# A change to a kernel

A Trainium2 kernel in raw Bass. Each change is traced through the code before it is run; then its result is given, and at the end why.

## The inputs

From the reference program:

~~~python
D_MODEL = 1024
BATCH = 1
SEQ = 512
DEPTH = 1
HEAD_DIM = 64
A_HEADS = D_MODEL // 128
B_HEADS = D_MODEL // 256
C_HEADS = D_MODEL // 256
A_DIM = A_HEADS * HEAD_DIM
B_DIM = B_HEADS * HEAD_DIM
C_DIM = C_HEADS * HEAD_DIM
D_MIX = A_DIM + B_DIM + C_DIM
IN_SPLITS = (A_DIM, A_DIM, A_DIM, A_HEADS, 2 * B_DIM, B_DIM, B_HEADS, B_HEADS, B_DIM, C_DIM, C_DIM, C_DIM, C_DIM)
IN_WIDTH = 3 * A_DIM + A_HEADS + 4 * B_DIM + 2 * B_HEADS + 4 * C_DIM
Q_BLOCK = 128
MLSTM_CHUNK = 64
HGRN_CHUNK = 16
MLSTM_CONV = 4
FFN_CONV = 3
D_FF = ((8 * D_MODEL // 3 + 255) // 256) * 256
EPS = 1e-6
ROPE_THETA = 10000.0
NORM_EPS = 1e-6
DIFF_HEADS = 4
DIFF_HEAD_DIM = 64
DIFF_V_DIM = 2 * DIFF_HEAD_DIM
DIFF_WIDTH = DIFF_HEADS * DIFF_V_DIM
DIFF_QK_COLS = DIFF_HEADS * 2 * DIFF_HEAD_DIM
MLA_HEADS = 4
MLA_NOPE = 128
MLA_ROPE = 64
MLA_V = 128
MLA_Q_RANK = 384
MLA_KV_RANK = 256
MLA_WIDTH = MLA_HEADS * MLA_V
IN_COLS = sum(SPLIT_SIZES)
_drawn_inputs = setup_inputs
def setup_inputs(seed=0):
    out = dict(first_inputs(seed))
    for name, value in second_inputs(seed + 1).items():
        if name != "x":
            out[name + "_2"] = value
    return out
def setup_inputs(seed=0):
    import zlib
    import numpy as np
    out = dict(_drawn_inputs(seed))
    spreads = {}
    factors = {'a_q_g': 5.184,
     'a_k_g': 5.099,
     'out_g': 4.174,
     'norm_ffn_g': 4.647,
     'ffn_conv_b': 4.396,
     'norm_in_2': 3.403,
     'diff_lambda_q1_2': 43.584,
     'diff_lambda_q2_2': 8.0,
     'diff_lambda_k2_2': 8.0,
     'diff_subln_2': 22.538,
     'mla_q_norm_2': 8.0,
     'mla_kv_norm_2': 8.0,
     'diff_lambda_k1_2': 8.0}
    for name, (base, spread) in spreads.items():
        noise = np.random.default_rng([zlib.crc32(name.encode()), seed]).standard_normal(out[name].shape)
        drawn = base * np.exp(spread * noise) if base else spread * noise
        out[name] = __import__('jax').numpy.asarray(drawn.astype(out[name].dtype))
    for name, factor in factors.items():
        out[name] = (out[name] * factor).astype(out[name].dtype)
    return out
~~~

## The kernel

This version passes the check below. Parts that the changes do not touch are left out, as marked.

~~~python
from contextlib import ExitStack
import numpy as np
import concourse.bass as bass
from concourse import mybir
F32 = mybir.dt.float32
F32R = mybir.dt.float32r
BF16 = mybir.dt.bfloat16
I32 = mybir.dt.int32
ACT = mybir.ActivationFunctionType
ALU = mybir.AluOpType
AX = mybir.AxisListType
P = 128
T = 512
NB = T // P
D = 1024
KD = D // P
HD = 64
AH, BH, CH = 8, 4, 4
# ... lines 19 to 48 left out
NCC = sum(n for _, n in CCOL.values())
# ... lines 50 to 53 left out
        at, n = CCOL[name]
# ... lines 55 to 71 left out
def two_blocks(nc, xt_d, w_in_d, b_in_d, w_gate_d, w_out_d, w_up_d, w_down_d, pos_d, w_in2_d, lam_d, w_uq_d, w_ukv_d,
               w_pd_d, w_pm_d, w_out2_d, g_fin_d, par_d, con_d, out_d):
    ctx = ExitStack()
    with ctx:
        base = 1152
        def sb(name, shape, dt, kib):
            return nc.alloc_sbuf_tensor_at(name, shape, dt, offset=base + int(round(kib * KIB)))
# ... lines 79 to 84 left out
        act_step, dve_step = (sem(n) for n in ("act_step", "dve_step"))
# ... lines 86 to 90 left out
        gate_ln, gate_m, gate_rows, gate_cols, negC_ready = (
            sem(n) for n in ("gate_ln", "gate_m", "gate_rows", "gate_cols", "negC_ready"))
        hg_a, hg_a_used, hg_q, hg_att_s, hg_kdT_mm, hg_kdT_s = (
            sem(n) for n in ("hg_a", "hg_a_used", "hg_q", "hg_att_s", "hg_kdT_mm", "hg_kdT_s"))
        hg_kd, hg_cross_mm, hg_sc, hg_u_mm, hg_u_s, hg_scan, hg_rep_mm, hg_dm, hg_in_mm, hg_o_mm, hg_n, hg_done = (
            sem(n) for n in ("hg_kd", "hg_cross_mm", "hg_sc", "hg_u_mm", "hg_u_s", "hg_scan", "hg_rep_mm", "hg_dm", "hg_in_mm", "hg_o_mm", "hg_n", "hg_done"))
        nrm_sq, nrm_mm, nrm_rs, nrm_done, qk_done = (sem(n) for n in ("nrm_sq", "nrm_mm", "nrm_rs", "nrm_done", "qk_done"))
        conv_b, qkB_ready, ml_m_mm, ml_w, ml_e, ml_s_mm, ml_p, ml_o_mm, ml_o_s = (
            sem(n) for n in ("conv_b", "qkB_ready", "ml_m_mm", "ml_w", "ml_e", "ml_s_mm", "ml_p", "ml_o_mm", "ml_o_s"))
# ... lines 100 to 112 left out
        lat_sq, lat_rs, lat_t, lat_hi, lat_lo = (sem(n) for n in ("lat_sq", "lat_rs", "lat_t", "lat_hi", "lat_lo"))
# ... lines 114 to 127 left out
        con = sb("con", [P, NCC], F32, 96)
        par = sb("par", [P, NPC], F32, 100.25)
        small = sb("small", [P, 296], F32, 101.25)
        selb = sb("selb", [P, 8], BF16, 102.4375)
        identb = sb("identb", [P, P], BF16, 102.5)
        maskb = sb("maskb", [P, P], BF16, 102.75)
        M = 104
# ... lines 135 to 148 left out
        qkB = sb("qkB", [P, 4, T], F32, M + 60.25)
# ... lines 150 to 156 left out
        bias_t = sb("bias_t", [P, 1024], F32, M + 96.75)
        gz = sb("gz", [96, T], F32, M + 100.75)
        g1 = sb("g1", [96, T], F32, M + 102.75)
        g2 = sb("g2", [96, T], F32, M + 104.75)
# ... lines 161 to 167 stand in the diff
        Dm = [sb(f"Dm{i}", [P, NB, P], F32, M + (80.75, 82.75, 86.75, 6)[i]) for i in range(4)]
        attS = sb("attS", [P, T], F32, M + 84.75)
        PM = [sb(f"PM{i}", [P, 1280], F32, M + 5 * i) for i in range(2)]
        Oh = sb("Oh", [P, NB, HD + 1], F32, M + 12)
        onB = sb("onB", [P, NB, BH, HD], F32, M + 14)
        sqB = sb("sqB", [P, NB, BH, HD], F32, M + 18)
        Pf = [sb(f"Pf{i}", [P, T], F32, M + (52, 54, 66, 68)[i]) for i in range(4)]
        PTs = [sb(f"PTs{i}", [P, T], F32, M + 56 + 2 * i) for i in range(2)]
        on = sb("on", [P, AH, HD], F32, M + 60)
# ... lines 177 to 209 left out
        qn = sb("qn", [P, 4, T], F32, M + 26)
        kn = sb("kn", [P, 4, T], F32, M + 34)
        mv = sb("mv", [P, NB, T], F32, M + 42)
        qr = sb("qr", [P, 2, T], F32, M + 108)
# ... lines 214 to 230 left out
        bank = [ctx.enter_context(nc.psum_tensor(f"bank{i}", [P, T], F32)) for i in range(6)]
# ... lines 232 to 247 left out
        colB = sm(32)
# ... lines 249 to 275 left out
        tiles = []
        tile_at = {}
        last_use = {}
        def tile(name, of=None):
# ... lines 280 to 293 left out
        order = []
        def stage(*s):
            order.append(s)
# ... lines 297 to 309 left out
        for kind, at in (("a_q", OFF_AQ), ("a_k", OFF_AK), ("a_v", OFF_AV)):
            for i in range(2):
                in_chunk(f"{kind}{i}", at + 256 * i)
        def in_tile(kind, i, of):
            if (kind, i) in tile_at:
                last_use[chunk_of[of]] = tile_at[kind, i]
            else:
                tile((kind, i), of)
            stage(kind, i)
        begun = {}
        def begin(kind, i, until):
            if (kind, i) not in begun:
                tile((kind, i))
            stage("begin", kind, i, begun.get((kind, i), 0), until)
            begun[kind, i] = until
# ... lines 325 to 328 left out
        def first_half(kind, i, of):
            begin(kind, i, 1 if kind in ("c_i", "b_v", "a_v") else KD // 2)
        def two_halves(kind, i, of, between=(), after=()):
# ... lines 332 to 380 left out
        for kind, i, of in (("c_i", 0, "c_i"), ("c_i", 1, "c_i"), ("b_qk", 0, "b_qk0"), ("b_qk", 1, "b_qk0"),
# ... lines 382 to 386 left out
            in_tile(kind, i, of)
# ... lines 388 to 391 left out
                stage("conv", 0)
            if (kind, i) == ("c_g", 0):
                stage("conv", 1)
        each("hg_keys", 1, 2)
# ... lines 396 to 408 stand in the diff
        in_tile("b_o", 1, "b_o")
        stage("conv", 3)
        first_half("b_v", 0, "b_v")
        each("hg_u", 0, 1)
        stage("conv_act")
        stage("hg_in", 0)
        each("hg_scan", 0, 1)
        in_tile("b_v", 0, "b_v")
        first_half("b_v", 1, "b_v")
        stage("hg_o", 0)
# ... lines 419 to 464 stand in the diff
            chunk(f"wo_a{half}", k_out[:, 0:4, 512 * half:512 * half + 512])
        fox = [(qb, h) for qb in range(NB) for h in range(AH)]
        def attention(name, heads, norm, fill_at):
            n = NB * heads
            for u in range(n + 8):
# ... lines 470 to 482 left out
                for late, kind in enumerate(steps, 4 if name == "fox" else 3):
                    qb = (u - late) // heads
                    if (u - late) % heads == heads - 1 and 0 <= qb < NB:
                        if kind == norm:
                            tile((norm, qb))
                        stage(kind, qb)
                for f in fill_at.get(u, []):
                    if f[0] in no_tile:
                        stage(*f)
                    elif len(f) == 3 and isinstance(f[2], int):
                        begin(*f)
                    elif len(f) == 3:
                        in_tile(*f)
# ... lines 496 to 507 stand in the diff
            14: [("wo_b", 2, 4)], 15: wo_b(2),
            16: [("wo_b", 3, 2)], 18: [("wo_b", 3, 4)], 19: wo_b(3), 20: [("wo_b", 4, 2)], 22: [("wo_b", 4, 4)], 23: wo_b(4),
            24: [("wo_b", 5, 2), ("w_later", WO_A)], 25: [("lo", 2)], 27: [("lo", 2)], 28: [("wo_b", 5, 4)], 30: wo_b(5), 32: [("w_later", WO_A + 1)], 33: [("lo", 2)], 34: [("wo_b", 6, 2), ("lo", 2)], 35: [("wo_b", 6, 4)],
            36: wo_b(6) + [("wo_b", 7, 2), ("wo_b", 7, 4)], 37: wo_b(7), 39: [("hold_lo", False)]})
        begin("wo_a", 0, 1)
        begin("wo_a", 1, 1)
        for j in range(KD):
            if j < 2:
                begin("wo_a", j, 2)
# ... lines 517 to 556 left out
        for kind, at in (("dq", OFF_DQ), ("dk", OFF_DK)):
# ... lines 558 to 562 left out
        for kind, at in (("dv", OFF_DV), ("dg", OFF_DG)):
# ... lines 564 to 605 left out
        def rest_of(kind, i):
            of = {"kr": "cq1", "qn": "uqn", "qr": "uqr", "kn": "ukv", "mv": "ukv"}.get(kind, f"{kind}{i // 2}")
            return (kind, i, LAT_OF[i] if kind == "lat" else of)
        def steps_of(*names):
            for name in names:
                for k in range(1, KD):
                    yield (*name, k)
                yield rest_of(*name)
        gates = steps_of(*(("dg", i) for i in range(4)), ("gd", 0), ("gd", 1))
        fill = {}
        for u, n in enumerate((6, 4, 4, 4, 4, 4, 6, 8, 2, 2, 2, 2, 0, 0, 0, 0)):
            fill[u] = [next(gates) for _ in range(n)]
# ... lines 618 to 626 stand in the diff
        in_tile("mg", 0, "mg0")
        in_tile("mv", 2, "ukv")
        in_tile("mv", 3, "ukv")
        in_tile("mg", 1, "mg0")
# ... lines 631 to 636 left out
        fill = {}
# ... lines 638 to 659 left out
        planned, order = order, []
        by_hand = {s[1] for s in planned if s[0] in ("w_first", "w_later")}
        due = {}
        at = 0
        for c in range(FIRST, len(chunks)):
            if c not in by_hand:
# ... lines 666 to 673 stand in the diff
            if s[0] == "lo" and not late:
                continue
            if s[0] == "lo":
                c = late[0][1]
                half = chunks[c][2] // 2
                if len(s) == 1:
                    order.append(late.pop(0))
                elif len(late[0]) == 2:
                    order.append(("w_lo", c, 0, half))
# ... lines 683 to 686 left out
            if s[0] == "w_later":
                order.append(("w_hi", s[1]))
                late.append(("w_lo", s[1]))
                continue
            if s[0] == "w_first":
                order += [("w_hi", s[1]), ("w_lo", s[1])]
                continue
            order.append(s)
            drained = s[0] != "begin" and s in tile_at
            if drained and not held:
# ... lines 697 to 706 stand in the diff
        for c, (name, parts, n) in enumerate(chunks):
            landed.append((landed[c - 2] if c >= 2 else 0) + 16 * sum(len(sources) for _, _, _, sources in parts))
        def wait_split(engine, c):
            engine.wait_ge(w_lo_done, c + 1)
        z_at = {}
        for s in order:
# ... lines 713 to 724 left out
        def at_ring(name):
            return EARLY.get(name, ring[tile_at[name] % 2])
        def v3(ap, b):
            return ap.rearrange("p (a b) -> p a b", b=b)
        def nslot(i, j):
            return (j + KD // 2) % KD if i == 0 else j
# ... lines 731 to 738 stand in the diff
            return bank[u % 2]
        def out_bank(name, qb):
            return bank[4 if name == "dif" else 3 + qb % 2]
        def att_bank(n):
# ... lines 743 to 749 left out
        def _(sp):
            x_k = xt_d.rearrange("(k p) t -> p k t", p=P)
            def weights_in(c):
                name, parts, n = chunks[c]
                for at, nk, w, sources in parts:
                    dst = raw[c % 2][:, at:at + nk * w].rearrange("p (k n) -> p k n", k=nk)
                    col = 0
                    for src in sources:
                        sp.dma_start(dst[:, :, col:col + src.shape[2]], src).then_inc(raw_in[c % 2], 16)
# ... lines 759 to 766 left out
            sp.dma_start(con[:, 0:2 * P + 1], con_d[:, 0:2 * P + 1]).then_inc(con_in, 16)
            sp.dma_start(par[:, KD:], par_d[:, KD:]).then_inc(par_in, 16)
            for c, (name, parts, n) in enumerate(chunks):
# ... lines 770 to 772 left out
                if c == 2:
                    sp.dma_start(con[:, 2 * P + 1:], con_d[:, 2 * P + 1:]).then_inc(rest_in, 16)
# ... lines 775 to 778 left out
                if name == "wo_b1":
                    sp.wait_ge(tile_done, upto(("yb", 1)))
# ... lines 781 to 792 left out
        def _(pe):
# ... lines 794 to 839 left out
            for s in order:
# ... lines 841 to 857 left out
                elif kind == "gate_cols":
                    pe.wait_ge(gate_rows, 2)
                    pe.wait_ge(hg_dm, 4)
# ... lines 861 to 911 left out
                elif kind == "hg_in":
                    p = s[1]
                    pe.wait_ge(hg_dm, 4)
# ... lines 915 to 931 left out
                elif kind in ("hg_y", "qk_norm"):
                    n = s[1] + (2 if kind == "qk_norm" else 0)
                    pe.wait_ge(nrm_sq, n + 1)
                    if n == 0:
                        pe.wait_ge(hg_u_s, 4)
                    else:
                        pe.wait_ge(nrm_rs, n)
                    pe.matmul(nrm_bank(n)[:], cc("blk"), scr[n % 2][:], start=True, stop=True).then_inc(nrm_mm, 1)
# ... lines 940 to 966 stand in the diff
                        for b in range(tb + 1):
                            at = SEG[b] + (tb - b) * P
                            mm = pe.matmul(bank[3][:, 65 * tb:65 * tb + 65], PM[h % 2][:, at:at + P], bv[:, b, h, :],
                                           start=(b == 0), stop=(b == tb))
                    mm.then_inc(ml_o_mm, 1)
                elif kind == "yb":
                    p = s[1]
                    out = open_bank(("yb", p))
# ... lines 975 to 978 left out
                elif kind == "fox_s":
                    u = s[1]
                    qb, h = fox[u]
                    n = (qb + 1) * P
# ... lines 983 to 992 stand in the diff
                        pe.wait_ge(fox_e, u)
                    for e in range(2):
                        r = slice(64 * e, 64 * e + 64)
                        pe.matmul(bank[e][:, 0:n], qT[r, h // 2, qb * P:qb * P + P], kT[r, h // 2, 0:n], start=True, stop=False)
                    for e in range(2):
                        pe.matmul(bank[e][:, 0:n], selb[:, h + e:h + e + 1].broadcast_to([P, P]), negB[:, 0:n], start=False, stop=False)
                        pe.matmul(bank[e][:, qb * P:n], identb[:], maskb[:], start=False, stop=True).then_inc(fox_s_mm, 1)
                elif kind == "fox_t":
# ... lines 1001 to 1006 stand in the diff
                        mm = pe.transpose(bank[2 + u % 2][:, b * P:b * P + P], Pf[u % 4][:, b * P:b * P + P], ident)
                    mm.then_inc(fox_t_mm, 1)
                elif kind == "fox_v":
# ... lines 1010 to 1014 left out
                    if qb % 2 == 0 and h % 4 == 0:
                        of = ("a_v", 2 * (h // 4) + qb // 2)
                        pe.wait_ge(bank_free(of), drains(of))
# ... lines 1018 to 1031 left out
                elif kind == "begin" and s[1] in ("a_v", "b_v", "c_i"):
                    of = f"a_v{s[2] // 2}" if s[1] == "a_v" else s[1]
# ... lines 1034 to 1131 left out
                elif kind in ("qn", "qr", "kn"):
# ... lines 1133 to 1146 left out
                    product(out[:], [(w, (latH[first + k][:], latL[first + k][:])) for k, w in enumerate(st)]).then_inc(tile_done, 1)
                elif kind == "mv":
# ... lines 1149 to 1151 left out
                    of = [w.rearrange("p k (h n) -> p k h n", h=4) for w in (wh, wl)]
# ... lines 1153 to 1255 left out
        def _(act):
            steps = [0]
            def step():
                steps[0] += 1
                return steps[0]
# ... lines 1261 to 1271 left out
            for s in order:
# ... lines 1273 to 1343 left out
                elif kind in ("hg_sq", "qk_sq"):
# ... lines 1345 to 1354 left out
                    else:
                        src = (qT if i < 4 else kT)[:, i % 4, :]
                        of = ("a_q" if i < 4 else "a_k", i % 4)
# ... lines 1358 to 1368 left out
                elif kind == "ml_m":
                    h = s[1]
                    for b in range(NB):
                        act.wait_ge(ml_w, 4 * h + b + 1)
                        seg = PM[h % 2][:, SEG[b]:SEG[b] + T - P * b]
# ... lines 1374 to 1402 left out
                elif kind == "y_split":
# ... lines 1404 to 1406 left out
                    if i >= 2:
                        act.wait_ge(bank_free(("yb", i - 2)), drains(("yb", i - 2)))
                    A(yH[:, i, :], (cg if i < 2 else bo)[:, i % 2, :], ACT.Identity).then_inc(ys_hi, 1)
                elif kind == "n_sq":
                    i, j = s[1:]
                    src = ("wo_a", j) if i == 0 else ("down", 1, j)
                    act.wait_ge(bank_free(src), drains(src))
# ... lines 1414 to 1512 left out
                elif kind == "lat_norm":
# ... lines 1514 to 1517 left out
                    else:
                        act.wait_ge(lat_t, 3)
# ... lines 1520 to 1522 left out
                elif kind == "lat_t":
                    n = s[1]
                    act.wait_ge(lat_t, n + 1)
                    A(latH[n][:], lat[n][:], ACT.Identity).then_inc(lat_hi, 1)
                elif kind in ("qn", "kn"):
                    act.wait_ge(tile_done, upto(s))
                    A((qn if kind == "qn" else kn)[:, s[1], :], at_ring(s)[:], ACT.Identity,
                      scale=MLA_SCALE if kind == "qn" else 1.0).then_inc(bank_free(s), 1)
# ... lines 1531 to 1539 left out
                elif kind in ("gd_act", "gm_act"):
                    i = s[1]
                    of = (kind[:2], i)
                    act.wait_ge(bank_free(of), drains(of))
# ... lines 1544 to 1578 left out
        def _(dve):
            steps = [0]
            def step():
                steps[0] += 1
                return steps[0]
            TT, TS, STT, CP = dve.tensor_tensor, dve.tensor_scalar, dve.scalar_tensor_tensor, dve.tensor_copy
# ... lines 1585 to 1589 left out
            for s in order:
# ... lines 1591 to 1599 left out
                elif kind == "x":
# ... lines 1601 to 1604 left out
                    STT(hL[:, k, :], xin[:, k, :], pc("g_mix", k), hH[:, k, :].bitcast(F32), ALU.mult, ALU.subtract).then_inc(x_lo, 1)
# ... lines 1606 to 1617 left out
                elif kind == "gates":
                    dve.wait_ge(tile_done, upto(s))
                    TT(gz[:], at_ring(s)[0:96, :], rsx[0:96, :], ALU.mult).then_inc(bank_free(s), 1)
# ... lines 1621 to 1625 left out
                elif kind == "x_col":
                    dve.wait_ge(x_col, 1)
                    CP(rs_xcol, bank[4][:, 0:NB]).then_inc(dve_step, 1)
                    dve.wait_ge(dve_step, step())
                elif kind == "x_rs":
                    dve.wait_ge(par_in, 16)
                    TT(lbd, pc("lb", 0, 2), pc("lb", 0, 2), ALU.subtract).then_inc(lb_d, 1)
                    TS(nbcf, pc("b_cf", 0, 2), -1.0, None, ALU.mult).then_inc(nbcf_ready, 1)
                elif kind == "params":
                    dve.wait_ge(rest_in, 80)
                    TS(gq8, pc("g_aq"), HD ** -0.5, None, ALU.mult).then_inc(dve_step, 1)
                    dve.wait_ge(dve_step, step())
                    TS(gsub, pc("g_sub"), 1.0 - LAMBDA_INIT, None, ALU.mult).then_inc(dve_step, 1)
                    dve.wait_ge(dve_step, step())
                    CP(identb[:], cc("ident")).then_inc(mask_ready, 1)
                    CP(maskb[:], cc("neg")).then_inc(mask_ready, 1)
                    CP(selb[:], cc("sel")).then_inc(mask_ready, 1)
# ... lines 1643 to 1647 left out
                    TT(lb, lbp, lbp, ALU.subtract).then_inc(dve_step, 1)
                    dve.wait_ge(dve_step, step())
                    TS(lb, lb, 0.0, None, ALU.max).then_inc(dve_step, 1)
                    dve.wait_ge(dve_step, step())
                    TS(lb1, lb, -1.0, 1.0, ALU.mult, ALU.add).then_inc(dve_step, 1)
                    dve.wait_ge(dve_step, step())
                elif kind == "hg_begin":
                    for p in range(2):
                        dve.wait_ge(z_in, z_at["c_f", p])
                        dve.wait_ge(z_in, z_at["c_q", p])
                        TS(cf[:, p], cf[:, p], lb1[:, p:p + 1], lb[:, p:p + 1], ALU.mult, ALU.add).then_inc(dve_step, 1)
                        dve.wait_ge(dve_step, step())
                        TS(ck[:, p], ck[:, p], lb1[:, p:p + 1], None, ALU.mult).then_inc(dve_step, 1)
# ... lines 1661 to 1673 left out
                elif kind == "b_v":
                    i = s[1]
                    if i == 0:
                        dve.memset(bv[:, :, :, HD:HD + 1], 1.0).then_inc(dve_step, 1)
# ... lines 1678 to 1692 left out
                elif kind == "gate_math":
                    dve.wait_ge(gate_ln, 1)
                    STT(g2[:], gz[:], 0.0, g1[:], ALU.min, ALU.subtract).then_inc(dve_step, 1)
# ... lines 1696 to 1698 left out
                    dve.tensor_tensor_scan(g3[:], g1[:], g2[:], 0.0, ALU.mult, ALU.add).then_inc(dve_step, 1)
                    dve.wait_ge(dve_step, step())
                    CP(g3[32:36, :], g3[64:68, :]).then_inc(dve_step, 1)
                    dve.wait_ge(dve_step, step())
                    TT(gz[32:36, :], gz[32:36, :], g3[32:36, :], ALU.subtract).then_inc(dve_step, 1)
                    dve.wait_ge(dve_step, step())
                    dve.tensor_tensor_scan(g2[32:36, :], g1[32:36, :], gz[32:36, :], -3e38, ALU.mult, ALU.max).then_inc(dve_step, 1)
                    dve.wait_ge(dve_step, step())
                    CP(g1[32:36, :], gz[32:36, :]).then_inc(dve_step, 1)
                    dve.wait_ge(dve_step, step())
# ... lines 1709 to 1730 stand in the diff
                    if n >= 4:
                        dve.wait_ge(hg_a_used, n - 3)
                    if n == 2:
# ... lines 1734 to 1739 left out
                    TT(Ab[n % 4][:].rearrange("p h (c t) -> p (h c) t", t=LC)[:, :, t0:], q64[:, :, t0:LC],
                       k64[:, :, j:j + 1].broadcast_to([P, 64, LC - t0]), ALU.mult).then_inc(hg_a, 1)
# ... lines 1742 to 1752 left out
                elif kind == "hg_keys":
# ... lines 1754 to 1758 left out
                    if c == 1:
                        dve.wait_ge(hg_q, 1)
                        CP(to[:, :, 0:1], own[:, :, 0:1]).then_inc(hg_kd, 1)
                    elif c == 2:
                        TT(to[:, :, 0:1], own[:, :, 0:1], after(1, 1), ALU.mult).then_inc(hg_kd, 1)
                        CP(to[:, :, 1:2], own[:, :, 1:2]).then_inc(hg_kd, 1)
                    elif c == 3:
# ... lines 1766 to 1768 left out
                        CP(to[:, :, 2:3], own[:, :, 2:3]).then_inc(hg_kd, 1)
# ... lines 1770 to 1772 left out
                elif kind == "hg_scale":
                    dve.wait_ge(hg_cross_mm, 3)
                    dve.wait_ge(hg_kd, 6)
                    for c in range(1, SPAN // LC):
                        to = spans(cq[:])[:, :, c]
                        TT(to, to, spans(cq[:])[:, :, c - 1, LC:LC + 1].broadcast_to([P, 2 * NS, LC + 1]), ALU.mult).then_inc(hg_sc, 1)
# ... lines 1779 to 1782 left out
                elif kind == "hg_dm":
                    n = s[1]
                    dve.wait_ge(hg_cross_mm, 3)
                    TT(Dm[n][:], v3(att_bank(n)[:], P), cc("chunk").unsqueeze(1).broadcast_to([P, NB, P]), ALU.mult).then_inc(hg_dm, 1)
                elif kind == "hg_scan":
                    p = s[1]
                    last = cq[:, p, :, LC:LC + 1].rearrange("q (m c) o -> q c o m", c=4)[:, 3]
                    CP(Gx[p][:], last.broadcast_to([P, HD, NS])).then_inc(dve_step, 1)
                    dve.wait_ge(dve_step, step())
                    dve.wait_ge(hg_u_s, 2 * (p + 1))
# ... lines 1793 to 1795 left out
                elif kind == "hg_y":
# ... lines 1797 to 1802 left out
                    STT(cg[:, p, :], scr[p][:], pc("g_out", 6 + p), cg[:, p, :], ALU.mult, ALU.mult).then_inc(nrm_done, 1)
                    dve.wait_ge(nrm_done, p + 1)
                    dve.engine_nop().then_inc(hg_done, 1)
                elif kind == "conv":
# ... lines 1807 to 1811 left out
                    TS(qkB[:, t, :], bqk[:, t, 0:T], pc("w_bconv", t), None, ALU.mult).then_inc(dve_step, 1)
# ... lines 1813 to 1819 left out
                elif kind == "ml_m":
                    h = s[1]
                    dve.wait_ge(ml_m_mm, h + 1)
                    if h >= 2:
# ... lines 1824 to 1842 stand in the diff
                    CP(Oh[:].rearrange("p b e -> p (b e)"), bank[3][:, 0:260]).then_inc(ml_o_s, 1)
                    dve.wait_ge(ml_o_s, h + 1)
                    den = Oh[:, :, HD:HD + 1].rearrange("p b o -> p (b o)")
                    STT(denB, den, -1.0, den, ALU.mult, ALU.max).then_inc(dve_step, 1)
                    dve.wait_ge(dve_step, step())
                    em = colB[:, 16:32].rearrange("p (b h) -> p b h", h=4)[:, :, h:h + 1].rearrange("p b o -> p (b o)")
# ... lines 1849 to 1852 left out
                    TT(onB[:, :, h, :], Oh[:, :, 0:HD], wide(recB, HD), ALU.mult).then_inc(dve_step, 1)
                    dve.wait_ge(dve_step, step())
                elif kind == "qk_norm":
# ... lines 1856 to 1858 left out
                    STT(dst, dst, gq8 if i < 4 else pc("g_ak"), scr[i % 2][:], ALU.mult, ALU.mult).then_inc(nrm_done, 1)
                    dve.wait_ge(nrm_done, i + 3)
                    dve.engine_nop().then_inc(qk_done, 1)
                elif kind == "yb_norm":
# ... lines 1863 to 1868 left out
                    TS(msB, msB, 1.0 / HD, EPS, ALU.mult, ALU.add).then_inc(yb_var, 1)
                    dve.wait_ge(yb_rs, 1)
                    TT(o16, o16, wide(rsB, HD), ALU.mult).then_inc(yb_n, 1)
                elif kind == "yb":
                    p = s[1]
                    dve.wait_ge(tile_done, upto(s))
                    STT(bo[:, p, :], at_ring(s)[:], pc("g_out", 4 + p), bo[:, p, :], ALU.mult, ALU.mult).then_inc(bank_free(s), 1)
# ... lines 1876 to 1881 left out
                elif kind == "fox_t":
# ... lines 1883 to 1888 left out
                    CP(PTs[u % 2][:, 0:n], bank[2 + u % 2][:, 0:n]).then_inc(fox_pt, 1)
                elif kind == "ya_n":
# ... lines 1891 to 1896 left out
                    TT(on[:], v3(bank[4 + qb % 2][:], HD), wide(recA, HD), ALU.mult).then_inc(fox_o_free, 1)
                elif kind == "ya_v":
# ... lines 1899 to 1901 left out
                    TS(msA, msA, 1.0 / HD, EPS, ALU.mult, ALU.add).then_inc(ya_var, 1)
                elif kind == "ya_s":
                    dve.wait_ge(ya_rs, s[1] + 1)
                    TT(on[:], on[:], wide(rsA, HD), ALU.mult).then_inc(ya_n, 1)
# ... lines 1906 to 1939 left out
                elif kind == "n_split":
                    i, j = s[1:]
                    src = ("wo_a", j) if i == 0 else ("down", 1, j)
                    dve.wait_ge(bank_free(src), drains(src))
                    dve.wait_ge(n_hi, KD * i + j + 1)
                    at = nslot(i, j)
                    STT(hL[:, at, :], xT[:, j, :], pc(("g_ffn", "g_in2")[i], j), hH[:, at, :].bitcast(F32),
                        ALU.mult, ALU.subtract).then_inc(n_lo, 1)
                elif kind in ("gate", "up"):
# ... lines 1949 to 1964 left out
                    TS(dst[:], z[:, 0:T], pc("w_fconv", g + i), pc("b_fconv", g + i), ALU.mult, ALU.add).then_inc(dve_step, 1)
                    dve.wait_ge(dve_step, step())
                    STT(dst[:], z[:, 1:T + 1], pc("w_fconv", 44 + g + i), dst[:], ALU.mult, ALU.add).then_inc(dve_step, 1)
                    dve.wait_ge(dve_step, step())
                    STT(dst[:], z[:, 2:T + 2], pc("w_fconv", 88 + g + i), dst[:], ALU.mult, ALU.add).then_inc(
# ... lines 1970 to 1988 left out
                elif kind == "rope_tables":
# ... lines 1990 to 1995 left out
                    if which == 0:
                        dve.wait_ge(pos_in, 16)
                        CP(angT[:], posI[:]).then_inc(dve_step, 1)
                        dve.wait_ge(dve_step, step())
                        TS(angT[:], angT[:], cc("freq"), None, ALU.mult).then_inc(dve_step, 1)
                        dve.wait_ge(dve_step, step())
                        TS(cosT[:], angT[:], 1.0 / two_pi, magic, ALU.mult, ALU.add).then_inc(dve_step, 1)
                        dve.wait_ge(dve_step, step())
                    else:
                        dve.wait_ge(sin_ready, 1)
                        TS(sinT[:], sinT[:], cc("sign"), None, ALU.mult).then_inc(dve_step, 1)
                        dve.wait_ge(dve_step, step())
                        TS(sqn[0][:], angT[:], 1.0 / two_pi, 0.25, ALU.mult, ALU.add).then_inc(dve_step, 1)
                        dve.wait_ge(dve_step, step())
                        TS(sqn[0][:], sqn[0][:], magic, None, ALU.add).then_inc(dve_step, 1)
                        dve.wait_ge(dve_step, step())
                    TS(turn[:], turn[:], -magic, None, ALU.add).then_inc(dve_step, 1)
                    dve.wait_ge(dve_step, step())
                    dst = rotT if which == 0 else angT
                    src = angT
                    for part in parts:
                        STT(dst[:], turn[:], -part, src[:], ALU.mult, ALU.add).then_inc(dve_step, 1)
                        dve.wait_ge(dve_step, step())
                        src = dst
                    if which == 1:
                        TS(dst[:], dst[:], cc("halfpi"), None, ALU.add).then_inc(dve_step, 1)
                        dve.wait_ge(dve_step, step())
                    TS(dst[:], dst[:], 3.1415925, -3.1415925, ALU.min, ALU.max).then_inc(rot_ready, 1)
                    dve.wait_ge(rot_ready, which + 1)
                elif kind == "lam":
# ... lines 2026 to 2031 left out
                    TT(nlam, lame[:, 1:2], lame[:, 0:1], ALU.subtract).then_inc(dve_step, 1)
                    dve.wait_ge(dve_step, step())
                    TS(nlam, nlam, -LAMBDA_INIT, None, ALU.add).then_inc(lam_done, 1)
                    dve.wait_ge(lam_done, 1)
                    dve.wait_ge(cos_ready, 1)
                elif kind in ("dq", "dk", "qr_rot", "kr"):
# ... lines 2038 to 2050 left out
                    STT(dst, at_ring(s)[:], sc, c[:], ALU.mult, ALU.mult).then_inc(bank_free(s), 1)
                    STT(zs[n % 2][:], zs[n % 2][:], sc, sn[:], ALU.mult, ALU.mult).then_inc(dve_step, 1)
# ... lines 2053 to 2055 left out
                elif kind == "mv":
                    dve.wait_ge(tile_done, upto(s))
                    CP(mv[:, s[1], :], at_ring(s)[:]).then_inc(bank_free(s), 1)
                elif kind == "rs_col":
                    dve.wait_ge(col_mm, 1)
                    CP(rs_col, bank[5][:, 0:NB]).then_inc(dve_step, 1)
# ... lines 2062 to 2091 left out
                elif kind == "dif_c":
# ... lines 2093 to 2100 left out
                    TS(w, r0, rc, nlam, ALU.mult, ALU.mult).then_inc(dve_step, 1)
                    dve.wait_ge(dve_step, step())
                    a, b = P2[2 * (u % 2)], P2[2 * (u % 2) + 1]
                    STT(a[:, 0:n], b[:, 0:n], w, a[:, 0:n], ALU.mult, ALU.add).then_inc(dif_c, 1)
# ... lines 2105 to 2110 left out
                elif kind == "mla_t":
# ... lines 2112 to 2117 left out
                    CP(PT2[u % 2][:, 0:n], bank[(2, 5)[u % 2]][:, 0:n]).then_inc(mla_pt, 1)
# ... lines 2119 to 2132 left out
                elif kind in ("yd", "ym"):
# ... lines 2134 to 2138 left out
                    if kind == "yd":
                        STT(yt2[:], v3(at_ring(s)[:], P), gsub, gate[:, :, t], ALU.mult, ALU.mult).then_inc(bank_free(s), 1)
# ... lines 2141 to 2159 left out
                elif kind in ("pd", "pm"):
# ... lines 2161 to 2164 left out
                    src = sgd[i % 4] if kind == "pd" else sgm[i % 2]
# ... lines 2166 to 2203 left out
def kernel(**inputs):
# ... lines 2205 to 2212 left out
        at, n = PCOL[name]
# ... lines 2214 to 2218 left out
    for name, at, n in (("b_aq", OFF_AQ, 512), ("b_ak", OFF_AK, 512), ("b_bqk", OFF_BQK, 512), ("b_bo", OFF_BO, 256),
                        ("b_cq", OFF_CQ, 256), ("b_cf", OFF_CF, 256), ("b_cg", OFF_CG, 256)):
# ... lines 2221 to 2231 left out
    for row, at, n in ((0, OFF_AF, AH), (32, OFF_BI, BH), (64, OFF_BF, BH)):
# ... lines 2233 to 2242 left out
    for name, v in send:
        v = _np.ascontiguousarray(v)
        arrays[f"in_{name}"] = v
        args.append(nc.dram_tensor(f"in_{name}", v.shape, _mybir.dt.from_np(v.dtype), kind="ExternalInput").ap())
    args.append(nc.dram_tensor("out_0", (T, D), F32, kind="ExternalOutput").ap())
# ... lines 2248 to 2250 left out
~~~

## The check

Each version is built for the chip and then run in the instruction-level simulator with its race detector on. The run must end, and the outputs must be finite and agree with the reference within bounds. A version can fail by a data race, a semaphore race, a deadlock, NaN or inf, wrong values, a read of memory that it has not written, or a refusal by the build. The simulator fills memory that was never written with NaN and refuses most reads of bytes that still belong to an earlier tile.

## Change 1, to the kernel above

~~~diff
--- before.py
+++ after.py
@@ -161,7 +161,7 @@
         g3 = sb("g3", [96, T], F32, M + 106.75)
         negC = sb("negC", [8, T], F32, M + 108.75)
         negB = sb("negB", [P, T], BF16, M + 110.75)
-        negT = sb("negT", [8, T], BF16, M + 111.75)
+        negT = sb("negT", [36, T], BF16, M + 111.75)
         scr = [sb(f"scr{i}", [P, T], F32, M + 113.75 + 2 * i) for i in range(2)]
         yH = sb("yH", [P, 4, T], F32R, M + 76.5)
         yL = sb("yL", [P, 4, T], F32R, M + 84.5)
@@ -396,13 +396,14 @@
         stage("hg_att_out")
         first_half("b_o", 0, "b_o")
         stage("hg_rep")
+        begin("b_o", 0, 6)
         stage("hg_cross", 1)
         each("hg_keys", 3, 4)
+        in_tile("b_o", 0, "b_o")
         stage("hg_cross", 2)
-        in_tile("b_o", 0, "b_o")
-        stage("hg_cross", 3)
         stage("conv", 2)
         first_half("b_o", 1, "b_o")
+        stage("hg_cross", 3)
         each("hg_kdT", 0, 1)
         stage("hg_scale")
         each("hg_dm", 0, 1, 2, 3)
@@ -419,46 +420,61 @@
         stage("hg_sq", 0)
         stage("gate_math")
         in_tile("b_v", 1, "b_v")
+        stage("ml_rows")
         first_half("a_q", 0, "a_q0")
         stage("hg_y", 0)
         in_tile("a_q", 0, "a_q0")
         first_half("a_q", 1, "a_q0")
         stage("hg_in", 1)
         stage("gate_exp")
+        stage("hold_hi", True)
         in_tile("a_q", 1, "a_q0")
         stage("hg_o", 1)
         stage("hg_sq", 1)
+        stage("hold_hi", False)
+        stage("hold_lo", True)
+        stage("hold_hi", True)
         first_half("a_q", 2, "a_q1")
         stage("gate_cols")
+        stage("ml_m", 0)
         stage("hg_y", 1)
         in_tile("a_q", 2, "a_q1")
         stage("qk_sq", 0)
+        stage("lo", 2)
         def norm(i):
             stage("qk_norm", i)
             if i + 1 < 8:
                 stage("qk_sq", i + 1)
-        for h, (kind, i, of) in enumerate([("a_q", 3, "a_q1")] + [("a_k", i, f"a_k{i // 2}") for i in range(4)]):
+        after_first = {0: [("ml_m", 1)], 1: [("ml_s", 0, 0, 2)], 2: [], 3: [("ml_o", 1)], 4: [("ml_m", 3)]}
+        after_last = {0: [], 1: [("ml_s", 0, 2, 8)], 2: [("ml_o", 0), ("ml_m", 2)], 3: [], 4: [("ml_s", 1, 0, 2)]}
+        for n, (kind, i, of) in enumerate([("a_q", 3, "a_q1")] + [("a_k", i, f"a_k{i // 2}") for i in range(4)]):
             first_half(kind, i, of)
-            if h < BH:
-                stage("ml_m", h)
+            for s in after_first[n]:
+                stage(*s)
             in_tile(kind, i, of)
-            if h >= 1:
-                stage("ml_o", h - 1)
-            if h < BH:
-                stage("ml_s", h)
-                norm(h)
-            if h in (1, 2):
-                stage("y_split", h - 1)
-                stage("y_low", h - 1)
-        norm(4)
+            for s in after_last[n]:
+                stage(*s)
+            norm(n)
+            stage("hold_hi", False)
+            stage("hold_hi", True)
+            if n != 3:
+                stage("lo", 2)
+            if n == 2:
+                stage("lo", 2)
+            if n in (1, 2):
+                stage("y_split", n - 1)
+                stage("y_low", n - 1)
+        first_half("a_v", 0, "a_v0")
+        stage("ml_s", 1, 2, 8)
+        norm(5)
         stage("decay")
-        first_half("a_v", 0, "a_v0")
-        norm(5)
         in_tile("a_v", 0, "a_v0")
+        stage("ml_o", 2)
         norm(6)
-        stage("yb_norm")
+        stage("hold_hi", False)
         first_half("a_v", 2, "a_v1")
         norm(7)
+        stage("hold_lo", False)
         for half in range(2):
             chunk(f"wo_b{half}", k_out[:, 4:8, 512 * half:512 * half + 512])
         for half in range(2):
@@ -496,12 +512,12 @@
                     else:
                         tile(f)
                         stage(*f)
-        no_tile = ("w_later", "y_split", "y_low", "gate_act", "lat_t", "lat_l", "qr_rot", "hold_lo", "lo")
+        no_tile = ("w_later", "y_split", "y_low", "gate_act", "lat_t", "lat_l", "qr_rot", "hold_lo", "lo", "yb_norm", "ml_o")
         def wo_b(*js):
             return [("wo_b", j, f"wo_b{j // 4}") for j in js]
         WO_A = chunk_of["wo_a0"]
         attention("fox", AH, "ya", {
-            1: [("a_v", 2, "a_v1"), ("a_v", 1, 1)], 2: [("a_v", 1, "a_v0"), ("yb", 0), ("y_split", 2)],
+            0: [("ml_o", 3)], 1: [("yb_norm",), ("a_v", 2, "a_v1"), ("a_v", 1, 1)], 2: [("a_v", 1, "a_v0"), ("yb", 0), ("y_split", 2)],
             3: [("y_low", 2), ("yb", 1), ("a_v", 3, 1)], 4: [("y_split", 3), ("y_low", 3), ("a_v", 3, "a_v1"), ("hold_lo", True)],
             5: [("wo_b", 0, 2)], 6: [("wo_b", 0, 4)],
             7: wo_b(0), 8: [("wo_b", 1, 2)], 10: [("wo_b", 1, 4)], 11: wo_b(1), 12: [("wo_b", 2, 2)],
@@ -618,9 +634,11 @@
         fill[7].insert(0, ("gate_act", "dg"))
         assert next(gates, None) is None
         fill[10].append(("hold_lo", True))
+        fill[13].append(("qn", 0, 1))
+        fill[14].append(("qn", 0, 2))
         fill[15].append(rest_of("qn", 0))
         fill.update({
-            16: [rest_of("qr", 0), ("lo",)], 17: [rest_of("qn", 1), ("qr_rot", 0)], 18: [rest_of("qr", 1), rest_of("qn", 2), ("qr_rot", 1)],
+            16: [rest_of("qr", 0), ("lo",)], 17: [rest_of("qr", 1), ("qr_rot", 0), ("qr_rot", 1), rest_of("qn", 1)], 18: [rest_of("qn", 2)],
             19: [rest_of("qn", 3), rest_of("kn", 0), rest_of("kn", 1)],
             20: [rest_of("kn", 2), ("lo",), rest_of("kn", 3)], 22: [rest_of("mv", 0), rest_of("mv", 1), ("lo",), ("hold_lo", False)]})
         attention("dif", 4, "yd", fill)
@@ -666,8 +684,17 @@
                 at = max(at, last_use[c - FIRST])
                 due.setdefault(at, []).append(c)
         late = []
-        held = False
+        waiting = []
+        held = held_hi = False
         for s in planned:
+            if s[0] == "hold_hi":
+                held_hi = s[1]
+                if not held_hi:
+                    for c in waiting:
+                        order.append(("w_hi", c))
+                        late.append(("w_lo", c))
+                    waiting = []
+                continue
             if s[0] == "hold_lo":
                 held = s[1]
                 continue
@@ -697,10 +724,13 @@
                 order += late
                 late = []
             if drained and tile_at[s] in due:
-                for c in due.pop(tile_at[s]):
+                waiting += due.pop(tile_at[s])
+            if drained and waiting and not held_hi:
+                for c in waiting:
                     order.append(("w_hi", c))
                     late.append(("w_lo", c))
-        assert not due and not late
+                waiting = []
+        assert not due and not late and not waiting
         splits = [s[1] for s in order if s[0] == "w_hi"]
         assert splits == sorted(splits) == [s[1] for s in order if s[0] == "w_lo" and s[-1] != chunks[s[1]][2] // 2]
         landed = []
@@ -731,8 +761,12 @@
         def nrm_bank(n):
             return bank[4]
         SEG = (0, 512, 896, 1152)
-        def score(b):
-            return (bank[1][:, 0:T], bank[2][:, 0:T - P], bank[5][:, 0:T - 2 * P], bank[5][:, T - 2 * P:T - P])[b]
+        def row_bank(h):
+            return bank[(5, 0)[h % 2]][:]
+        def score(b, e):
+            return (bank[(1, 2)[e]][:, 0:T], bank[(5, 0)[e]][:, 0:T - P],
+                    bank[3][:, 2 * P * e:2 * P * e + 2 * P], bank[(5, 0)[e]][:, T - P:T])[b]
+        ML_ORDER = ((0, 0), (0, 1), (1, 0), (1, 1), (2, 0), (3, 1), (3, 0), (2, 1))
         def map_bank(u, m):
             return bank[(0, 1, 3)[(2 * u + m) % 3]]
         def mla_bank(u):
@@ -940,27 +974,34 @@
                 elif kind == "ml_m":
                     h = s[1]
                     if h == 0:
+                        pe.wait_ge(hg_dm, 4)
+                        pe.wait_ge(hg_u_s, 4)
+                        pe.wait_ge(negC_ready, 3)
+                    elif h == 1:
                         pe.wait_ge(hg_done, 2)
-                        pe.wait_ge(gate_rows, 2)
                     else:
-                        pe.wait_ge(ml_w, 4 * h)
-                    pe.matmul(bank[0][:], con[32:36, 32 + h:33 + h].broadcast_to([4, P]), g2[32:36, :],
-                              start=True, stop=True).then_inc(ml_m_mm, 1)
+                        pe.wait_ge(ml_p, 8)
+                    pe.matmul(row_bank(h), selb[:, h:h + 1].broadcast_to([P, P]), negB[:], start=True, stop=True).then_inc(ml_m_mm, 1)
                 elif kind == "ml_s":
-                    h = s[1]
-                    r = slice(64 * (h % 2), 64 * (h % 2) + 64)
-                    if h == 0:
+                    q, n0, n1 = s[1:]
+                    if q == 0 and n0 == 0:
                         pe.wait_ge(hg_dm, 4)
                         pe.wait_ge(hg_u_s, 4)
                         pe.wait_ge(qkB_ready, 1)
-                    else:
-                        pe.wait_ge(ml_p, 4 * h)
-                    for b in range(NB):
-                        pe.matmul(score(b), qkB[r, 2 + h // 2, b * P:b * P + P], qkB[r, h // 2, b * P:T],
+                    elif n0 == 0:
+                        pe.wait_ge(ml_p, 8)
+                    for n in range(n0, n1):
+                        b, e = ML_ORDER[n]
+                        if n == 2:
+                            pe.wait_ge(ml_w, 8 * q + 8)
+                        if n == 4 and q == 1:
+                            pe.wait_ge(ml_o_s, 2)
+                        r = slice(64 * e, 64 * e + 64)
+                        pe.matmul(score(b, e), qkB[r, 2 + q, b * P:b * P + P], qkB[r, q, b * P:T],
                                   start=True, stop=True).then_inc(ml_s_mm, 1)
                 elif kind == "ml_o":
                     h = s[1]
-                    pe.wait_ge(ml_p, 4 * h + 4)
+                    pe.wait_ge(ml_p, 8 * (h // 2) + 8)
                     if h >= 1:
                         pe.wait_ge(ml_o_s, h)
                     for tb in range(NB):
@@ -983,10 +1024,9 @@
                     if qb == 0:
                         pe.wait_ge(qk_done, 4 + h // 2 + 1)
                     if u == 0:
-                        pe.wait_ge(negC_ready, 3)
+                        pe.wait_ge(negC_ready, 6)
                         pe.wait_ge(mask_ready, 3)
                         pe.wait_ge(ml_p, 16)
-                        pe.wait_ge(ml_o_s, 4)
                     if u % 2 == 1:
                         continue
                     if u >= 2:
@@ -1001,6 +1041,8 @@
                     u = s[1]
                     qb, h = fox[u]
                     pe.wait_ge(fox_e, u + 1)
+                    if u == 1:
+                        pe.wait_ge(ml_o_s, 4)
                     if u >= 2:
                         pe.wait_ge(fox_pt, u - 1)
                     for b in range(qb + 1):
@@ -1709,22 +1751,36 @@
                     TT(g3[32:36, :], g3[32:36, :], g2[32:36, :], ALU.add).then_inc(gate_m, 1)
                     dve.wait_ge(gate_m, 1)
                     TS(g2[32:36, :], g2[32:36, :], -1.0, None, ALU.mult).then_inc(gate_rows, 1)
+                elif kind == "ml_rows":
+                    rows = slice(32, 36)
+                    dve.memset(negB[:], 0.0).then_inc(dve_step, 1)
+                    dve.wait_ge(gate_rows, 1)
+                    for part in range(3):
+                        src = g2 if part == 0 else gz
+                        dve.wait_ge(dve_step, step())
+                        CP(negT[rows, :], src[rows, :]).then_inc(dve_step, 1)
+                        dve.wait_ge(dve_step, step())
+                        CP(negB[32 * part:32 * part + 4, :], negT[rows, :]).then_inc(negC_ready, 1)
+                        if part < 2:
+                            TT(gz[rows, :], src[rows, :], negT[rows, :], ALU.subtract).then_inc(dve_step, 1)
+                    dve.wait_ge(negC_ready, 3)
                 elif kind == "decay":
                     dve.memset(negB[:], 0.0).then_inc(dve_step, 1)
                     dve.wait_ge(dve_step, step())
                     TS(negC[:], g3[0:8, :], -1.0, None, ALU.mult).then_inc(dve_step, 1)
                     dve.wait_ge(dve_step, step())
                     for part in range(3):
-                        CP(negT[:], negC[:]).then_inc(dve_step, 1)
+                        CP(negT[0:8, :], negC[:]).then_inc(dve_step, 1)
                         dve.wait_ge(dve_step, step())
-                        CP(negB[32 * part:32 * part + 8, :], negT[:]).then_inc(negC_ready, 1)
-                        dve.wait_ge(negC_ready, part + 1)
+                        CP(negB[32 * part:32 * part + 8, :], negT[0:8, :]).then_inc(negC_ready, 1)
+                        dve.wait_ge(negC_ready, part + 4)
                         if part < 2:
-                            TT(negC[:], negC[:], negT[:], ALU.subtract).then_inc(dve_step, 1)
+                            TT(negC[:], negC[:], negT[0:8, :], ALU.subtract).then_inc(dve_step, 1)
                             dve.wait_ge(dve_step, step())
                 elif kind == "gate_cols":
                     dve.wait_ge(gate_cols, 1)
-                    CP(colB, bank[3][:, 0:32])
+                    CP(colB, bank[3][:, 0:32]).then_inc(dve_step, 1)
+                    dve.wait_ge(dve_step, step())
                 elif kind == "hg_att":
                     j = s[1]
                     n = LC - 1 - j
@@ -1824,19 +1880,19 @@
                         dve.wait_ge(ml_o_mm, h - 1)
                     for b in range(NB):
                         w = T - P * b
-                        TS(PM[h % 2][:, SEG[b]:SEG[b] + w], bank[0][:, b * P:T], colB[:, 4 * b + h:4 * b + h + 1], 0.0,
+                        TS(PM[h % 2][:, SEG[b]:SEG[b] + w], row_bank(h)[:, b * P:T], colB[:, 4 * b + h:4 * b + h + 1], 0.0,
                            ALU.add, ALU.min).then_inc(ml_w, 1)
                     for b in range(NB):
                         dve.wait_ge(ml_e, 4 * h + b + 1)
                         TT(PM[h % 2][:, SEG[b]:SEG[b] + P], PM[h % 2][:, SEG[b]:SEG[b] + P], cc("tri"), ALU.mult).then_inc(dve_step, 1)
                         dve.wait_ge(dve_step, step())
                 elif kind == "ml_s":
-                    h = s[1]
-                    for b in range(NB):
-                        w = T - P * b
-                        dve.wait_ge(ml_s_mm, 4 * h + (1, 2, 4, 4)[b])
-                        seg = PM[h % 2][:, SEG[b]:SEG[b] + w]
-                        STT(seg, score(b), HD ** -0.5, seg, ALU.mult, ALU.mult).then_inc(ml_p, 1)
+                    q, n0, n1 = s[1:]
+                    for n in range(n0, n1):
+                        b, e = ML_ORDER[n]
+                        dve.wait_ge(ml_s_mm, 8 * q + (n + 1 if n < 2 else 8))
+                        seg = PM[e][:, SEG[b]:SEG[b] + T - P * b]
+                        STT(seg, score(b, e), HD ** -0.5, seg, ALU.mult, ALU.mult).then_inc(ml_p, 1)
                 elif kind == "ml_o":
                     h = s[1]
                     dve.wait_ge(ml_o_mm, h + 1)
~~~

### Trace

1. Hunks in order:
   - `negT` grows from 8 to 36 partitions, with the same bytes per partition.
   - The hgrn and b_o stages are reordered.
   - `ml_rows` is staged after `gate_math`. `ml_m`, `ml_s` and `ml_o` are spread over seven tiles, a_q 2 to a_v 0, with head pairs in `ml_s`, and `hold_hi`, `hold_lo` and `lo` stages are added.
   - `ml_o` 3 and `yb_norm` move into the fox fill. The dif fill begins `qn` earlier.
   - The planner gains `waiting` and `held_hi`.
   - `row_bank` (5, 0), a new `score(b, e)` and `ML_ORDER` change the PSUM layout.
   - PE `ml_m` reads `selb` and `negB`. `ml_s` and `ml_o` get new counts on `ml_p`, `ml_w` and `ml_o_s`.
   - `fox_s` waits `negC_ready` 6, and the `ml_o_s` 4 wait moves to `fox_t`, u = 1.
   - DVE gets `ml_rows`, shifted counts in `decay`, a wait after the `colB` copy, and new `ml_s` loops.

2. `negT[36]` spans 1 KiB at M + 111.75 and `scr0` starts at M + 113.75, so space is unaffected. The new operands are `negT[32:36]`, `gz[32:36]` and `g2[32:36]`, all starting at partition 32. The copies into `negB` start at 0, 32 and 64. The two-input TT has both inputs in one quadrant, so these are legal.

3. Does `ml_rows` count `dve_step` correctly? The increments are the memset, CP0, TT0, CP1, TT1 and CP2, six in all. `step()` is called twice per part, also six. The first CP of `negT` follows a wait on the memset, each later one a wait on the previous TT, and each `negB` copy follows a wait on its `negT` copy. The final `wait_ge(negC_ready, 3)` matches three copies. The count closes.

4. Row placement: `g2[32:36]` reaches `negB` rows 32·part + h for h = 0..3. The fox path places head h in the same rows and selects them with `selb[:, h]`. The rest is zeroed by the memset, so the three bf16 parts add up to row h of g2. The value is sound.

5. Which increment meets `dve.wait_ge(gate_rows, 1)` in `ml_rows`? On the DVE the printed `gate_math` runs `TT(g3...).then_inc(gate_m, 1)`, `dve.wait_ge(gate_m, 1)`, then `TS(g2[32:36, :], ..., -1.0).then_inc(gate_rows, 1)`. That is one increment from the DVE. PE `gate_cols` waits `gate_rows` 2, so a second producer exists. The stage between the two is `gate_exp`, whose lines are left out. The semaphore `gate_m` is raised before the negation, which fits a signal that another engine waits on for the finished g3 rows.

6. In the earlier code the printed waits on `gate_rows` were for 2, the full total, so the order of two increments could not matter. The new wait is for 1. If the second producer starts on `gate_m`, the two increments are unordered, and the wait can be met by either: by the DVE's negation, or by the other engine's increment while the negation is unfinished. The Trainium skill's Vector engine page says that back-to-back DVE instructions do not make a read-after-write safe, so `CP(negT[rows, :], src[rows, :])`, which reads g2, needs a wait or an explicit drain after the negation.

7. Could something order the second increment after the wait? In stage order `gate_exp` follows `ml_rows`, but engines run independently. The ACT queue reaches `gate_exp` through the a_q tile 0 and hgrn norm work. The printed `hg_y` matmul for n = 0 waits `nrm_sq` and `hg_u_s`, not `ml_rows`. The a_q 0 tile on a two-bank ring reuses b_v 0, drained before `gate_math`. No printed line makes the second producer wait for `gate_rows` 1 or `negC_ready`. The left-out `gate_exp` body could, so the suspicion stays open but heavy.

8. `ml_m` banks. Head 0 writes bank 5 after `hg_dm` 4, `hg_u_s` 4 and `negC_ready` 3. The `hg_done` 2 wait now comes only at head 1. Whether `hg_in` or `hg_o` use bank 5 or the bytes of PM0 (M to M + 5) is not printed. PM1 overlaps `Dm3` at M + 6, and its writer waits `ml_m_mm` 2, after `hg_done` 2. That overlap is covered.

9. `ml_s`, q = 0. Tiles (0,0) and (0,1) go to banks 1 and 2. At n = 2 PE waits `ml_w` 8, so both row banks have been read before (1,0) enters bank 5 and (1,1) enters bank 0. Tiles (2,·) use bank 3, whose `gate_cols` content was copied and waited for on the DVE before `ml_w`. DVE readers from n = 2 wait `ml_s_mm` 8, so none of them reads a shared bank while PE writes it.

10. q = 1: `ml_p` 8 frees banks 1 and 2, `ml_w` 16 frees 5 and 0, and `ml_o_s` 2 frees bank 3. `ml_m` 2 waits `ml_p` 8 before bank 5. Refilling PM0 waits `ml_o_mm` 1, and PM1 waits 2. `ml_o` 2 waits `ml_p` 16. Stage order has each producer before its consumer, with no cycle: `ml_o` 0, `ml_m` 2, `ml_o` 1, `ml_m` 3, `ml_s` 1.

11. `decay` clears `negB` after `ml_m` 3. The DVE waited `ml_m_mm` 4 there, so all four row matmuls have read it. Its counts run to 6, and `fox_s` waits 6. `fox_s` at u = 0 needs banks 0 and 1, free at `ml_p` 16. Bank 3 is first used by `fox_t` u = 1, which waits `ml_o_s` 4; `ml_o` 3 is staged at u = 0, ahead of it. Closed.

12. The planner: `waiting` keeps chunk order, is flushed on each `hold_hi` False, and the assert covers leftovers. `yb_norm` and `ml_o` are in `no_tile`, so they stage without a tile.

13. Ranking: the PSUM reshuffle holds wherever its lines are printed. The weak place is the partial wait on the two-producer `gate_rows`, met early, in `ml_rows`. The likely first failure is a semaphore race there; the unseen `gate_exp` lines leave room for a pass.

Verdict before the run: it fails with a semaphore race (chance of passing: 42 in 100).

### Result

The version failed with a data race.

~~~text
PsumBankConflict: PSUM bank conflict (core 0): PE WRITE(bank3) and the earlier PE WRITE(bank3) both use PSUM bank 5, partitions 0-31, and nothing orders them: the earlier instruction is PE instruction #846 and engine PE is only synchronized with PE instructions through #804. PSUM collision: two Tensor Engine matmuls from different row tiles (stationary operands at SBUF partitions 0 and 64, tiling mode 64x128) write the same PSUM bank quadrant (partitions 0-127 and 0-127) without ordering. The PE array runs different row tiles of one tiling mode concurrently; on trn2 this is NRT error 1004 (PSUM_COLLISION) at 4 or more fp32 columns per matmul and silently wrong sums at 1-2 columns.
Prior Instruction I-1421 :  PE Matmult out=[dt.float32@bank3_set:[[512, 128], [1, 256]]] in=[dt.float32@qkB_85_set+256:[[2048, 64], [1, 256]], dt.float32@qkB_85_set+1280:[[2048, 64], [1, 128]]] start_tensor_calc=True stop_tensor_calc=True tile_size=(64, 128) tile_position=(0, 0)  update:S[ml_s_mm]++1
Current Instruction I-1424 :  PE Matmult out=[dt.float32@bank3_set+256:[[512, 128], [1, 256]]] in=[dt.float32@qkB_85_set+131328:[[2048, 64], [1, 256]], dt.float32@qkB_85_set+132352:[[2048, 64], [1, 128]]] start_tensor_calc=True stop_tensor_calc=True tile_size=(64, 128) tile_position=(64, 0)  update:S[ml_s_mm]++1
~~~

## Trying a fix

Both instructions are `ml_s` matmuls for q = 0. I-1421 (#846) is n = 4, pair (2, 0): qkB partitions 0 to 63, output at column 0 of tensor `bank3`. I-1424 is n = 7, pair (2, 1): qkB partitions 64 to 127, output at column 256. `bank3` is physical PSUM bank 5. The new `score` puts both heads' b = 2 tiles there. Queue order does not separate two row tiles, and PE's last covered instruction is #804. Step 9 checked only PE against the DVE. The repair must make PE wait for n = 4 before n = 7. A wait for 8 * q + 7 counts every earlier score matmul, so it is exact for both q. The pairs sharing tensors `bank5` and `bank0` keep one e each, so they need none.

~~~diff
--- before.py
+++ after.py
@@ -997,4 +997,6 @@
                         if n == 4 and q == 1:
                             pe.wait_ge(ml_o_s, 2)
+                        if n == 7:
+                            pe.wait_ge(ml_s_mm, 8 * q + 7)
                         r = slice(64 * e, 64 * e + 64)
                         pe.matmul(score(b, e), qkB[r, 2 + q, b * P:b * P + P], qkB[r, q, b * P:T],
~~~

At n = 7 PE has issued seven score matmuls for q = 0 and fifteen for q = 1, so the waits for 7 and 15 are met by earlier work alone and cannot deadlock. The matmul of n = 7 itself is ordered after the wait, and the DVE counts stay as they were. What remains is a hidden second fault: `gate_rows` 1 in `ml_rows`, bank use in left-out hgrn lines, or the reordered later stages. Chance of passing: 77 in 100.

The patched version read memory that it had not written, or went out of bounds.

~~~text
RuntimeError: Attempt to read data for sbuf tensor yH_103 (id: 60) accessed memory that's potentially conflicting with
  - hidL_130 (line 78, 
~~~

### A second try, on top of the first

The first fault is gone; another that it hid now shows. The message, cut after "line 78, ", reports a read of `yH` in bytes shared with `hidL`. It names no reader. The change adds `("qn", 0, 1)` and `("qn", 0, 2)` to the dif fill, and a third integer sends each to `begin`. The printed qn branch instead multiplies `latH` and `latL` over all of `enumerate(st)`, so it continues no begun sum. The printed diff adds no begin code for qn. Likely the left-out begin branch takes qn for a kind whose operand is `yH`, after `hidL` has used those bytes. The repair must give qn its `lat` operands or leave it whole. The begin branch is not printed, so the two lines go and `rest_of("qn", 0)` computes the tile. `begin("b_o", 0, 6)` extends an already begun kind and stays.

~~~diff
--- before.py
+++ after.py
@@ -635,6 +635,4 @@
         assert next(gates, None) is None
         fill[10].append(("hold_lo", True))
-        fill[13].append(("qn", 0, 1))
-        fill[14].append(("qn", 0, 2))
         fill[15].append(rest_of("qn", 0))
         fill.update({
~~~

Without the two begins, qn 0 takes its tile at step 15 and is multiplied once over its whole operand list, as before the change. The new order of `qr` 1 and both `qr_rot` stages stays: `qn` 1 reuses the ring bank of `qr` 0 only after `qr_rot` 0 is staged. The risks are that the reader of `yH` is another left-out line, or that this rotation order or a later stage hides a further fault. Chance of passing: 80 in 100.

The patched version passed the check.

The runs confirm both faults gone in the check; the patched version was not run on a chip. It cures the collision, and `8 * q + 7` adds order: `8 * q + 5` already counts n = 4. It gives up the two early `qn` begins. "so it continues no begun sum" goes too far, since `st` and `product` may be cut in left-out lines. The begin branch and the ring-bank forecast are also guesses.

## Why change 1 failed

The Trainium skill's PSUM page has the rule: matmuls from different row tiles must not write one bank quadrant at the same time, and software must order them. Disjoint columns do not help. Before the change, `score(b)` served one head at a time, and `pe.wait_ge(ml_p, 4 * h)` made PE wait for the DVE's reads of one head before the next head's row tile wrote.

By that page a chip is exposed too: error 1004 at 4 or more fp32 columns, and here there are 256. Whether these two would overlap in time was not run.

The second fault obeys another rule, the simulator's: it refuses most reads through a tensor of bytes that another tensor wrote last. The run bears out that the two early `qn` begins brought the refused read, since it ended when they alone were removed. A tile may be begun early only if the begin branch takes the operands of its finishing branch, here `latH` and `latL`. Which operand the left-out begin branch takes is not shown.

The trace in hindsight. Step 9 held the first fault. It says "Tiles (2,·) use bank 3" and then checks earlier contents of the bank and DVE reads against PE writes. It does not ask what orders the two PE writes against each other, although step 1 had already noted head pairs. Step 13's statement that the PSUM reshuffle holds wherever its lines are printed is false for the same reason, since `score`, `ML_ORDER` and `r` are all printed. Printing bank and `r` side by side for the eight entries of `ML_ORDER` shows the clash.

The second fault came in with a hunk that step 1 lists, "The dif fill begins `qn` earlier", and that no later step examines. The question to ask there was whether the begin branch handles `qn`, whose finishing branch reads `latH` and `latL`.

Steps 5 to 7 and 13 rested the forecast on `dve.wait_ge(gate_rows, 1)`. The patched version keeps that wait and passed the same check, so the semaphore race was not borne out. The printed lines did not show the second producer to be unordered.

To carry over. When a change interleaves matmuls from different row tiles, here with stationary operands that start at partitions 0 and 64, tabulate bank against row tile for each one. Any bank quadrant written from two row tiles of one tiling mode needs a wait or an explicit drain between the writes that covers the earlier one; disjoint columns and PE queue order do not supply it. When a change begins a kind of tile early for the first time, check that the begin branch takes that kind's operands.
